# A change to a kernel

A Trainium2 kernel in Tile. Each change is traced through the code before it is run; then its result is given, and at the end why.

## The inputs

From the reference program:

~~~python
D_MODEL = 1024
BATCH = 1
SEQ = 512
DEPTH = 2
CHUNK = 64
D_PLE = 256
N_EVEN = (DEPTH + 1) // 2
N_ODD = DEPTH // 2
D_FF = 2816
A_HEADS = 8
A_KV_HEADS = 2
A_GROUP = A_HEADS // A_KV_HEADS
A_HEAD_DIM = 64
A_WIDTH = A_HEADS * A_HEAD_DIM
A_KV_WIDTH = A_KV_HEADS * A_HEAD_DIM
A_WINDOW = 128
A_PREV_CHUNKS = A_WINDOW // CHUNK
B_WIDTH = 512
B_BLOCKS = 8
B_BLOCK = B_WIDTH // B_BLOCKS
B_CONV = 4
RG_C = 8.0
AB_PROJ = A_WIDTH + 2 * A_KV_WIDTH + 2 * B_WIDTH
C_HEADS = 8
C_HEAD_DIM = 128
C_WIDTH = C_HEADS * C_HEAD_DIM
C_CONV = 4
C_PROJ = 4 * C_WIDTH + 2 * C_HEADS
DN_ALPHA = (2.0 * DEPTH) ** 0.25
DN_BETA = (8.0 * DEPTH) ** -0.25
LN_EPS = 1e-5
NORM_EPS = 1e-6
NEG = -1e30
kernel_name = 'hybrid_swa_rglru_gdn_deepnorm_macaron'
~~~

The reference program's inputs, by name, type and shape:

~~~text
x: float32 [1, 512, 1024]
p: float32 [2, 1, 512, 256]
ffn1_wg: float32 [2, 1024, 2816]
ffn1_wu: float32 [2, 1024, 2816]
ffn1_wd: float32 [2, 2816, 1024]
ffn2_wg: float32 [2, 1024, 2816]
ffn2_wu: float32 [2, 1024, 2816]
ffn2_wd: float32 [2, 2816, 1024]
ln_g: float32 [2, 3, 1024]
ln_b: float32 [2, 3, 1024]
ple_wg: float32 [2, 1024, 1024]
ple_bg: float32 [2, 1024]
ple_wp: float32 [2, 256, 1024]
ab_w_in: float32 [1, 1024, 1792]
a_sinks: float32 [1, 8]
b_conv_w: float32 [1, 4, 512]
b_conv_b: float32 [1, 512]
b_wa: float32 [1, 8, 64, 64]
b_ba: float32 [1, 512]
b_wx: float32 [1, 8, 64, 64]
b_bx: float32 [1, 512]
b_lam: float32 [1, 512]
ab_w_out: float32 [1, 1024, 1024]
c_w_in: float32 [1, 1024, 4112]
c_conv_w: float32 [1, 4, 3072]
c_a_log: float32 [1, 8]
c_dt_bias: float32 [1, 8]
c_norm_g: float32 [1, 128]
c_w_out: float32 [1, 1024, 1024]
~~~

## The kernel

This version passes the check below. Parts that the changes do not touch are left out, as marked.

~~~python
import numpy as np
import concourse.bass as bass
import concourse.bacc as bacc
import concourse.tile as tile
from concourse import mybir
from concourse.bass_utils import run_bass_kernel_spmd
F32 = mybir.dt.float32
F32R = mybir.dt.float32r
AF = mybir.ActivationFunctionType
ALU = mybir.AluOpType
AX = mybir.AxisListType
P = 128
T = 512
D = 1024
DFF = 2816
KD = D // P
MF = DFF // P
NB = T // P
FULL = slice(0, T)
HALVES = (slice(0, T // 2), slice(T // 2, T))
NSLOT = 8
HSLOT = 4
NRAW = 3
NTILES = 4 * 3 * KD * MF + 2 * (KD + 2) * KD + (14 + 8) * KD + 8 + (32 + 8) * KD
NUNITS = -(-NTILES // NSLOT)
ALPHA = float((2.0 * 2) ** 0.25)
LN_EPS = 1e-5
NORM_EPS = 1e-6
VCOLS = {}
def _vec_layout():
    n = 0
    for name, w in (("ln_g", 48), ("ln_b", 48), ("ple_bg", 16), ("b_conv_w", 16), ("b_conv_b", 4),
                    ("b_ba", 4), ("b_bx", 4), ("b_lam", 4), ("c_conv_w", 96), ("c_norm_g", 1),
                    ("a_sinks", 8), ("c_a_log", 8), ("c_dt_bias", 8)):
        VCOLS[name] = (n, w)
        n += w
    return n
NV = _vec_layout()
CID, CONE, CTRI, CMASK, CIC, CLEV = 0, 128, 256, 384, 512, 544
LEVELS = (1, 2, 4, 8, 16)
NCONST = CLEV + 32 * len(LEVELS)
NEG = -1e30
class Op:
    __slots__ = ("eng", "name", "a", "kw", "out", "ins")
    def __init__(self, eng, name, a, kw):
        self.eng, self.name, self.a, self.kw = eng, name, a, kw
        aps = [x for x in a if isinstance(x, bass.AP)]
        self.out = aps[0]
        self.ins = aps[1:] + [x for n, x in kw.items() if n != "accum_out" and isinstance(x, bass.AP)]
def cells(ap):
    name = ap.tensor.name
    dims = list(ap.ap)
    c0 = ap.offset % dims[0][0]
    c1 = c0 + sum((n - 1) * st for st, n in dims[1:])
    return [(name, c) for c in range(c0 // P, c1 // P + 1)]
class Eng:
    SETS = {AF.Silu: 1, AF.Exp: 2, AF.Gelu_apprx_tanh: 4, AF.Abs_reciprocal_sqrt: 8, AF.Sqrt: 16, AF.Tanh: 7, AF.Abs: 2}
    LAT = 0.13
    def __init__(self, e, kind, k):
        self.e, self.kind, self.k, self.t, self.set = e, kind, k, 0.0, 0
        self.l = Later(self)
    def __getattr__(self, name):
        return lambda *a, **kw: self.issue(Op(self, name, a, kw))
    def issue(self, op):
        getattr(self.e, op.name)(*op.a, **op.kw)
        ready = self.k.ready
        t = max(self.t, self.at(op))
        if self.kind == "PE":
            for c in cells(op.out):
                t = max(t, self.k.avail.get(c[0], 0.0))
        self.t = t + self.cost(op)
        for c in cells(op.out):
            ready[c] = self.t + self.LAT
        if "accum_out" in op.kw:
            for c in cells(op.kw["accum_out"]):
                ready[c] = self.t + self.LAT + 0.1
    def at(self, op):
        ready = self.k.ready
        return max([ready.get(c, 0.0) for x in op.ins for c in cells(x)] + [0.0])
    def cost(self, op):
# ... lines 81 to 87 left out
        if self.kind == "PE":
# ... lines 89 to 92 left out
            return 2 * max(0.107 * n / P, 0.000417 * w) + 0.004
        small = sum(1 for x in ins[1:] if x.shape[-1] == 1 and n > 1 and len(x.shape) == 2)
        if self.kind == "V":
            if op.name in ("tensor_scalar", "tensor_copy", "memset") and not psum:
# ... lines 97 to 100 left out
        if self.kind == "S":
            c = (0.053 if psum else 0.095) + 0.00083 * n + (0.093 if "accum_out" in kw else 0)
            c += 0.093 * sum(isinstance(kw.get(x), bass.AP) for x in ("scale", "bias"))
            if op.name == "activation":
# ... lines 105 to 113 left out
    def __init__(self, eng):
        self.eng = eng
    def __getattr__(self, name):
        return lambda *a, **kw: Op(self.eng, name, a, kw)
class Kern:
# ... lines 119 to 121 left out
        self.V, self.S = Eng(tc.nc.vector, "V", self), Eng(tc.nc.scalar, "S", self)
        self.G, self.PE = Eng(tc.nc.gpsimd, "G", self), Eng(tc.nc.tensor, "PE", self)
# ... lines 124 to 131 left out
    def name(self, s):
        self.cnt += 1
        return f"{s}{self.cnt}"
    def tl(self):
        return self.big.tile([P, T], F32, tag="T", name=self.name("t"))
    def quarters(self):
        t = self.tl()
        return [t[:, c * P:(c + 1) * P] for c in range(4)]
    def tiny(self, n=8):
        if n <= 8:
            return self.tpool.tile([P, 8], F32, tag="y", name=self.name("y"))[:, 0:n]
        return self.t32pool.tile([P, 32], F32, tag="y32", name=self.name("y"))[:, 0:n]
    def st32(self):
        return self.spool.tile([P, 32], F32, name=self.name("s"))
    def ps(self):
        self.until(lambda: self.banks)
        return self.take_bank()
    def take_bank(self):
        t = self.banks.pop(0)
        p_ = self.psp.tile([P, T], F32, tag="ps", name=self.name("ps"))
        self.avail[p_.tensor.name] = t
        return p_
    def bank(self, keep=2):
        while len(self.banks) <= keep:
            yield None
        return self.take_bank()
    def psfree(self, eng):
        self.banks.append(eng.t + 0.1)
    def col(self, name, i, n=1):
        c = VCOLS[name][0] + i
        return self.vec[:, c:c + n]
    def due_at(self, op, lag=0.4):
        ops = op if isinstance(op, list) else [op]
        eng = ops[0].eng
        t = max(eng.at(o) for o in ops)
        if eng is self.PE:
            return t + PELAG
        if t <= eng.t + 0.2:
            t = 0.0
        return max(t - 0.1, eng.t - lag)
    def tick(self):
        if self.ticking:
            return False
        self.ticking = True
        moved = False
        for g in list(self.gens):
            n = 0
            while n < 12:
                n += 1
                op = g[1]
                if op is not None:
                    if self.due_at(op) > self.PE.t:
                        break
                    for o in op if isinstance(op, list) else [op]:
                        o.eng.issue(o)
                    moved = True
                try:
                    g[1] = next(g[0])
                except StopIteration:
                    self.gens.remove(g)
                    moved = True
                    break
                if g[1] is None:
                    break
        self.ticking = False
        return moved
    def spawn(self, gen, prio=3):
        return self.enlist([gen, None, prio])
    def enlist(self, g):
        n = sum(1 for o in self.gens if o[2] <= g[2])
        self.gens.insert(n, g)
        return g
    def until(self, cond):
        n, t0 = 0, self.PE.t
        while not cond():
            if not self.tick():
                at = [self.due_at(g[1]) for g in self.gens if g[1] is not None]
                self.PE.t = max(self.PE.t + 0.02, min(at) if at else 0.0)
            n += 1
            assert n < 100000
        if DEBUG and self.PE.t > t0 + 0.5:
            import sys
            fr = sys._getframe(2)
            print(f"held at {t0:.1f} for {self.PE.t - t0:.1f} by {fr.f_code.co_name}:{fr.f_lineno}")
    def settle(self, *aps):
        at = max([self.ready.get(c, 0.0) for x in aps for c in cells(x)] + [0.0])
        while at > self.PE.t + 0.05:
            if not self.tick():
                nxt = [self.due_at(g[1]) for g in self.gens if g[1] is not None]
                self.PE.t = max(self.PE.t + 0.02, min([at] + nxt))
    def dma_unit(self, v):
        t = self.wraw.tile([P, NSLOT * P], F32, tag="wraw", name=self.name("wr"))
        self.nc.sync.dma_start(t, self.a["w"][v])
        self.raw[v] = t
        self.landing(t, 3.5)
    def splitter(self):
        while self.nsplit < 2 * NUNITS:
# ... lines 229 to 236 left out
            hi, lo = self.tl(), self.tl()
            yield self.S.l.copy(hi.bitcast(F32R), r)
            yield self.V.l.tensor_tensor(lo.bitcast(F32R), r, hi, ALU.subtract)
            self.units[v] = (hi, lo)
            self.nsplit += 1
    def w(self, desc):
        u, s = divmod(self.nslot, HSLOT)
        if s == 0:
            late = self.nsplit <= u + 2
            prio = 0 if late else 4
            if prio != self.split_gen[2] and self.split_gen in self.gens:
                self.gens.remove(self.split_gen)
                self.split_gen[2] = prio
                self.enlist(self.split_gen)
            self.until(lambda: u in self.units)
            self.units.pop(u - 1, None)
        self.order.append(desc)
        self.nslot += 1
        hi, lo = self.units[u]
        s = slice(s * P, (s + 1) * P)
        return hi[:, s].bitcast(F32R), lo[:, s].bitcast(F32R)
    def mm3(self, out, w, xh, xl, start, stop):
        wh, wl = w
        xh, xl = xh.bitcast(F32R), xl.bitcast(F32R)
        self.settle(wh, wl, xh)
        self.PE.matmul(out, wl, xh, start=start, stop=False)
        self.tick()
        self.PE.matmul(out, wh, xh, start=False, stop=False)
        self.tick()
        self.PE.matmul(out, wh, xl, start=False, stop=stop)
        self.tick()
    def landing(self, t, after=3.0):
        at = self.PE.t + after
        for c in cells(t):
            self.ready[c] = at
    def split(self, src):
        xh, xl = self.tl(), self.tl()
        yield self.S.l.copy(xh.bitcast(F32R), src)
        yield self.V.l.tensor_tensor(xl.bitcast(F32R), src, xh, ALU.subtract)
        return xh, xl
    def transposes(self, out, src, n=NB):
        return [self.PE.l.transpose(out[:, c * P:(c + 1) * P], src[:, c * P:(c + 1) * P], self.ident) for c in range(n)]
    def group(self, descs, x, nk=KD, halves=False):
        ps = [self.ps() for _ in descs]
        ws = {}
        for cs in (HALVES if halves else (FULL,)):
            for k in range(nk):
                xh, xl = x(k, cs)
                for m, (p_, d) in enumerate(zip(ps, descs)):
                    if (k, m) not in ws:
                        ws[k, m] = self.w(d(k))
# ... lines 288 to 291 left out
    def mtile(self, desc, x, nk=KD):
        p_ = self.ps()
        for k in range(nk):
            xh, xl = x(k, FULL)
            self.mm3(p_, self.w(desc(k)), xh, xl, k == 0, k == nk - 1)
        return p_
    def x(self, k, cs):
        half = 0 if cs.stop == T // 2 else 1
        self.until(lambda: self.napply[half] > k)
        return self.xh[k], self.xl[k]
    def h(self, k, cs):
        self.until(lambda: self.hs[k] is not None)
        return self.hs[k]
    def y(self, k, cs):
        self.until(lambda: self.ys[k] is not None)
        return self.ys[k]
# ... lines 308 to 311 left out
        def evac(j, pg, pu):
            t = self.tl()
            yield self.S.l.activation(t, pg, AF.Silu)
            self.psfree(self.S)
            yield self.V.l.tensor_tensor(t, t, pu, ALU.mult)
            self.psfree(self.V)
            self.hs[j] = yield from self.split(t)
# ... lines 319 to 327 left out
    def resid_ln(self, i, l, fac, desc, y, nk, ngroup, nhalf):
        S, V, G, PE = self.S, self.V, self.G, self.PE
# ... lines 330 to 333 left out
        def first(p_):
            yield V.l.scalar_tensor_tensor(xf[0], p_, fac, xf[0], ALU.mult, ALU.add)
            self.psfree(V)
            hi, lo = yield from self.split(xf[0])
            pc = yield from self.bank(0)
            yield [PE.l.matmul(pc, self.ones128, hi.bitcast(F32R), start=True, stop=False),
                   PE.l.matmul(pc, self.ones128, lo.bitcast(F32R), start=False, stop=True)]
            yield V.l.tensor_tensor(xf[0], xf[0], pc, ALU.subtract)
            st["q"], st["s"] = self.tl(), self.tl()
            for m in range(1, KD):
                yield V.l.scalar_tensor_tensor(xf[m], xf[m], ALPHA, pc, ALU.mult, ALU.subtract)
            self.psfree(V)
            yield S.l.activation(st["q"], xf[0], AF.Square)
            st["c"] = True
        def take(m, p_, cs, free, add):
            while not st["c"]:
                yield None
            yield V.l.scalar_tensor_tensor(xf[m][:, cs], p_[:, cs], fac, xf[m][:, cs], ALU.mult, ALU.add)
            if free:
                self.psfree(V)
            sq = self.tl()
            yield S.l.activation(sq[:, cs], xf[m][:, cs], AF.Square)
            a, s, q = xf[m][:, cs], st["s"][:, cs], st["q"][:, cs]
            yield add.l.tensor_tensor(s, xf[0][:, cs] if m == 1 else s, a, ALU.add)
            yield add.l.tensor_tensor(q, q, sq[:, cs], ALU.add)
            for half in range(2):
                if cs == FULL or cs == HALVES[half]:
# ... lines 361 to 363 left out
        else:
            ps = [self.mtile(desc(0), y, nk)]
        for m, p_ in enumerate(ps):
            self.spawn(first(p_) if m == 0 else take(m, p_, FULL, True, G), 1)
        for m in range(max(ngroup, 1), KD - nhalf):
            if m == KD - nhalf - 2 or nk == KD:
                self.ahead = 12 if nk == MF else 14
            self.spawn(take(m, self.mtile(desc(m), y, nk), FULL, True, G), 1)
        S.activation(self.tiny(1), self.epsln, AF.Abs_reciprocal_sqrt)
        ms = range(KD - nhalf, KD)
# ... lines 374 to 377 left out
        st["p"] = [self.ps() for _ in range(2)]
        for half, cs in enumerate(HALVES):
            for m in ms:
                for k in range(nk):
# ... lines 382 to 388 left out
    def tail(self, i, l, half, cs, st):
        S, V, PE = self.S.l, self.V.l, self.PE.l
# ... lines 391 to 394 left out
        for p_, a in ((p1, st["s"][:, cs]), (p2, st["q"][:, cs])):
            t = self.tl()
            hi, lo = t[:, 0:n].bitcast(F32R), t[:, n:T].bitcast(F32R)
            yield S.copy(hi, a)
            yield V.tensor_tensor(lo, a, t[:, 0:n], ALU.subtract)
            yield [PE.matmul(p_, self.ones1024, hi, start=True, stop=False),
                   PE.matmul(p_, self.ones1024, lo, start=False, stop=True)]
        c, d = self.tl(), self.tl()
        msq, w = c[:, 0:n], c[:, n:T]
        A, mA = d[:, 0:n], d[:, n:T]
        yield S.activation(msq, p1, AF.Square)
        yield V.tensor_tensor(w, p2, msq, ALU.subtract)
        yield S.activation(A, w, AF.Abs_reciprocal_sqrt, bias=self.epsln)
        yield S.activation(msq, A, AF.Square)
        yield V.scalar_tensor_tensor(msq, w, LN_EPS, msq, ALU.add, ALU.mult)
        yield V.scalar_tensor_tensor(A, msq, 3.0, A, ALU.subtract, ALU.mult)
        yield V.tensor_tensor(mA, p1, A, ALU.mult)
        if half:
# ... lines 413 to 415 left out
    def apply(self, i, l, half, cs, A, mA):
        S, V = self.S.l, self.V.l
# ... lines 418 to 421 left out
        for r in range(KD + 2):
            if r < KD:
                cc = (i * 3 + l) * KD + r
                us[r] = self.tl()
                yield S.activation(us[r][:, n:T], mA, AF.Identity, bias=self.col("ln_b", cc), scale=self.lgp[:, cc:cc + 1])
                yield V.scalar_tensor_tensor(us[r][:, 0:n], self.xf[r][:, cs], self.lgm[:, cc:cc + 1], A, ALU.mult, ALU.mult)
            if 0 <= r - 1 < KD:
                k = r - 1
                u = us.pop(k)
                yield V.tensor_tensor(self.xf[k][:, cs], u[:, 0:n], u[:, n:T], ALU.add)
                if half == 0:
                    self.xh[k], self.xl[k] = self.tl(), self.tl()
                yield S.copy(self.xh[k][:, cs].bitcast(F32R), self.xf[k][:, cs])
            if r >= 2:
                k = r - 2
                yield V.tensor_tensor(self.xl[k][:, cs].bitcast(F32R), self.xf[k][:, cs], self.xh[k][:, cs], ALU.subtract)
                self.napply[half] = k + 1
    def load_p(self, i):
        self.p = [None, None]
        raw = []
        for k in range(2):
            t = self.tl()
            self.nc.sync.dma_start(t, self.a["p"][i, k])
            self.landing(t, 6.0)
            raw.append(t)
        for k in range(2):
            self.p[k] = yield from self.split(raw[k])
    def ple(self, i):
        S, V = self.S.l, self.V.l
        last = i == 1
        new = [None] * KD
        def px(k, cs):
            self.until(lambda: self.p[k] is not None)
            return self.p[k]
        def evac(m, p_, pp):
            t = self.tl()
            yield S.activation(t, p_, AF.Tanh, bias=self.hbg[:, i * KD + m:i * KD + m + 1], scale=0.5)
            self.psfree(self.S)
            yield V.scalar_tensor_tensor(t, t, 1.0, pp, ALU.add, ALU.mult)
            self.psfree(self.V)
            yield V.scalar_tensor_tensor(self.xf[m], t, 0.5, self.xf[m], ALU.mult, ALU.add)
            if last:
                self.nc.sync.dma_start(self.a["out"][m], self.xf[m])
            else:
                new[m] = yield from self.split(self.xf[m])
        self.spawn(self.load_p(i), 2)
        first = self.group([lambda k, m=m: ("ple_wg", i, k, m) for m in range(4)], self.x, halves=True)
        for m in range(KD):
            p_ = first[m] if m < 4 else self.mtile(lambda k: ("ple_wg", i, k, m), self.x)
# ... lines 471 to 475 left out
        def x(k, cs):
            self.until(lambda: new[k] is not None)
            return new[k]
        self.x = x
    def softplus(self, x, n):
        S, V = self.S.l, self.V.l
        e, s, s2, p_, o = (self.tiny(n) for _ in range(5))
        yield S.activation(e, x, AF.Abs)
        yield S.activation(e, e, AF.Exp, scale=-1.0)
        yield V.tensor_scalar(s2, e, 2.0, None, ALU.add)
        yield V.reciprocal(s2, s2)
        yield V.tensor_tensor(s, e, s2, ALU.mult)
        yield V.tensor_tensor(s2, s, s, ALU.mult)
        yield V.tensor_scalar(p_, s2, 1.0 / 17, None, ALU.mult)
        for k in range(7, 0, -1):
            yield V.scalar_tensor_tensor(p_, p_, 1.0 / (2 * k + 1), s2, ALU.add, ALU.mult)
        yield V.scalar_tensor_tensor(p_, p_, 1.0, s, ALU.add, ALU.mult)
        yield V.tensor_scalar(o, x, 0.0, None, ALU.max)
        yield V.scalar_tensor_tensor(o, p_, 2.0, o, ALU.mult, ALU.add)
        return o
    def mixer_ab(self):
        S, V = self.S.l, self.V.l
# ... lines 498 to 509 left out
        def evac(m, p_):
            kind, j = m
            t = self.tl()
            yield S.copy(t, p_)
            self.psfree(self.S)
            if kind == "k":
                self.kt = t
            elif kind == "v":
                pv = yield from self.bank()
                yield self.transposes(pv, t)
                o = self.tl()
                yield S.copy(o, pv)
                self.psfree(self.S)
                self.vtok = o
            elif kind == "q":
# ... lines 525 to 528 left out
                while self.done[j] < 2:
                    yield None
                p_ = yield from self.bank()
                yield self.transposes(p_, self.on[j])
                self.ys[j] = yield from self.split(p_)
# ... lines 534 to 536 left out
        def go(m, p_):
            self.spawn(self.bx_evac(m[1], p_) if m[0] == "bx" else evac(m, p_), 3 if m[0] == "q" else 1)
        first = (("k", 0), ("v", 0), ("q", 0), ("bx", 0))
        for m, p_ in zip(first, self.group([din(m) for m in first], self.x, halves=True)):
            go(m, p_)
        self.spawn(self.rg_sqrt())
# ... lines 543 to 548 left out
    def attn(self, j, hh, q):
        S, V, PE = self.S.l, self.V.l, self.PE.l
        h = 4 * hh + j
        rows = slice(64 * hh, 64 * hh + 64)
        on = self.on[j]
        sink = self.col("a_sinks", h)
# ... lines 555 to 557 left out
        for pair in range(2):
            segs = [(0, 0, 128, 0), (1, 0, 256, 128)] if pair == 0 else [(2, 128, 384, 0), (3, 256, 512, 256)]
            n = 384 if pair == 0 else 512
            ps = yield from self.bank()
            yield [PE.matmul(ps[:, c0:c0 + k1 - k0], q[rows, b * P:(b + 1) * P], kt[rows, k0:k1], start=True, stop=True)
                   for b, k0, k1, c0 in segs]
            sc = self.tl()
            bias = self.bias[h]
            two = lambda t: t.rearrange("p (b k) -> p b k", b=2)
            if pair == 0:
                yield V.scalar_tensor_tensor(sc[:, 0:n], ps[:, 0:n], 0.125, bias[:, 0:n], ALU.mult, ALU.add)
            else:
                yield V.scalar_tensor_tensor(two(sc), two(ps), 0.125, bias[:, None, 128:384].to_broadcast([P, 2, 256]),
                                             ALU.mult, ALU.add)
            self.psfree(self.V)
            nm, rs, es, rd = (self.tiny(2) for _ in range(4))
            if pair == 0:
                for bi, (b, k0, k1, c0) in enumerate(segs):
                    yield V.tensor_reduce(nm[:, bi:bi + 1], sc[:, c0:c0 + k1 - k0], AX.X, ALU.max)
            else:
                yield V.tensor_reduce(nm, two(sc), AX.X, ALU.max)
            yield V.tensor_scalar(nm, nm, sink, -1.0, ALU.max, ALU.mult)
            for bi, (b, k0, k1, c0) in enumerate(segs):
                yield S.activation(sc[:, c0:c0 + k1 - k0], sc[:, c0:c0 + k1 - k0], AF.Exp, bias=nm[:, bi:bi + 1],
                                   accum_out=rs[:, bi:bi + 1])
            yield S.activation(es, nm, AF.Exp, bias=sink)
            yield V.tensor_tensor(rd, rs, es, ALU.add)
            yield V.reciprocal(rd, rd)
            pt = yield from self.bank()
            yield self.transposes(pt, sc, n // P)
            ptn = self.tl()
            yield S.copy(ptn[:, 0:n], pt[:, 0:n])
            self.psfree(self.S)
            while self.vtok is None:
                yield None
            po = yield from self.bank()
            ops = []
            for bi, (b, k0, k1, c0) in enumerate(segs):
                nk = (k1 - k0) // P
                for kb in range(nk):
# ... lines 598 to 603 left out
            yield V.tensor_tensor(dst, po[:, 0:128].rearrange("p (b f) -> p b f", b=2),
                                  rd[:, :, None].to_broadcast([P, 2, 64]), ALU.mult)
            self.psfree(self.V)
        self.done[j] += 1
    def conv(self, p_, cols, bias=None):
        S, V = self.S.l, self.V.l
        o = self.tl()
        if bias is None:
            yield S.activation(o, p_, AF.Identity, scale=cols[3])
        else:
            yield S.activation(o, p_, AF.Identity, bias=bias, scale=cols[3])
        for d in (1, 2, 3):
            yield V.scalar_tensor_tensor(o[:, d:T], p_[:, 0:T - d], cols[3 - d], o[:, d:T], ALU.mult, ALU.add)
        self.psfree(self.V)
        return o
    def bx_evac(self, t, p_):
        o = yield from self.conv(p_, [self.col("b_conv_w", j * 4 + t) for j in range(4)], self.col("b_conv_b", t))
        hi, lo = yield from self.split(o)
        self.rg[t] = [o, hi, lo]
    def gates(self, t):
        self.until(lambda: self.rg[t] is not None)
        x, xh, xl = self.rg[t]
        one = lambda k, cs: (xh, xl)
        pa = self.mtile(lambda k: ("b_wa", 0, 0, t), one, 1)
        px = self.mtile(lambda k: ("b_wx", 0, 0, t), one, 1)
        self.spawn(self.rg_lru(t, x, pa, px))
    def rg_lru(self, t, x, pa, px):
        S, V = self.S.l, self.V.l
        th, ti, w, e = self.tl(), self.tl(), self.tl(), self.tl()
        s2, s4 = self.sp2[:, t:t + 1], self.sp4[:, t:t + 1]
        yield S.activation(w, pa, AF.Tanh, bias=self.hba[:, t:t + 1], scale=0.5)
        self.psfree(self.S)
        yield S.activation(ti, px, AF.Tanh, bias=self.hbx[:, t:t + 1], scale=0.5)
        self.psfree(self.S)
        yield S.activation(th, w, AF.Tanh, bias=s2, scale=s2)
        yield S.activation(w, w, AF.Exp, bias=s4, scale=s4)
        yield V.scalar_tensor_tensor(ti, ti, 1.0, x, ALU.add, ALU.mult)
        yield V.tensor_scalar(w, w, 1.0, None, ALU.add)
        yield V.scalar_tensor_tensor(e, th, 1.0, w, ALU.add, ALU.mult)
        yield V.scalar_tensor_tensor(w, e, 4.0, w, ALU.subtract, ALU.mult)
        yield V.tensor_tensor(e, th, w, ALU.mult)
        yield V.tensor_scalar(e, e, 0.5, 1.0, ALU.mult, ALU.add)
        self.rg[t] = th
        self.sqrt += 1
# ... lines 648 to 650 left out
        yield V.scalar_tensor_tensor(th, th, -0.25, ti, ALU.mult, ALU.mult)
        yield V.tensor_tensor_scan(ti, e, th, 0.0, ALU.mult, ALU.add)
        while self.bg[t] is None or self.sqrt < 6:
            yield None
        yield V.tensor_tensor(ti, ti, self.bg[t], ALU.mult)
        self.ys[4 + t] = yield from self.split(ti)
    def rg_sqrt(self):
        S = self.S.l
        while self.sqrt < 4:
            yield None
        yield [S.activation(self.rg[t], self.rg[t], AF.Sqrt) for t in range(4)]
        self.sqrt = 5
        while any(b is None for b in self.bg):
            yield None
        yield [S.activation(b, b, AF.Gelu_apprx_tanh) for b in self.bg]
        self.sqrt = 6
    def mixer_c(self):
        S, V = self.S.l, self.V.l
# ... lines 669 to 671 left out
        self.ba_ready = False
        self.junk = self.tl()
        self.active = 0
        self.kqv = {}
        def evac(m, p_):
            kind, h = m
            if kind == "z":
                t = self.tl()
                yield S.activation(t, p_, AF.Silu)
                self.psfree(self.S)
                self.zs[h] = t
                return
            ti = {"q": 0, "k": 8, "v": 16}[kind] + h
            o = yield from self.conv(p_, [self.col("c_conv_w", j * 24 + ti) for j in range(4)])
            yield S.activation(o, o, AF.Silu)
            self.kqv[m] = o
        first = C_ORDER[:4]
        self.spawn(self.ba_proj())
        for h in range(8):
            self.spawn(self.gdn(h))
        for m, p_ in zip(first, self.group([din(m) for m in first], self.x, halves=True)):
            self.spawn(evac(m, p_), 1)
        for m in C_ORDER[4:]:
            self.spawn(evac(m, self.mtile(din(m), self.x)), 1)
        self.resid_ln(1, 1, 1.0, lambda m: (lambda k: ("c_out", 0, k, m)), self.y, KD, 4, 3)
    def ba_proj(self):
        S, V, G, PE = self.S.l, self.V.l, self.G.l, self.PE.l
        while self.napply[1] < KD:
            yield None
        pb = yield from self.bank()
        for c in range(NB):
            yield [PE.matmul(pb[:, c * 16:(c + 1) * 16], self.xf[k][:, c * P:(c + 1) * P], self.w16[:, k * 16:(k + 1) * 16],
                             start=k == 0, stop=k == KD - 1) for k in range(KD)]
        v3 = lambda t: t.rearrange("p (c h) -> p c h", c=NB)
        y3 = v3(pb[:, 0:64])
        beta, y, ea, g = self.st32(), self.tiny(32), self.tiny(8), self.tiny(32)
        yield S.activation(v3(beta), y3[:, :, 0:8], AF.Tanh, scale=0.5)
        yield V.tensor_scalar(beta, beta, 0.5, 0.5, ALU.mult, ALU.add)
        yield V.tensor_tensor(v3(y), y3[:, :, 8:16], self.col("c_dt_bias", 0, 8)[:, None, :].to_broadcast([P, NB, 8]), ALU.add)
        self.psfree(self.V)
        sp = yield from self.softplus(y, 32)
        yield S.activation(ea, self.col("c_a_log", 0, 8), AF.Exp)
        yield V.scalar_tensor_tensor(v3(g), v3(sp), -1.0, ea[:, None, :].to_broadcast([P, NB, 8]), ALU.mult, ALU.mult)
        pc = yield from self.bank()
        yield [PE.matmul(pc[:, 0:32], self.tri, g, start=True, stop=True),
               PE.matmul(pc[:, 32:64], self.ones, g, start=True, stop=True)]
        gc, ngc, negegc, egl, kdf = (self.st32() for _ in range(5))
        yield V.tensor_copy(gc, pc[:, 0:32])
        yield V.tensor_scalar(ngc, gc, -1.0, None, ALU.mult)
        yield V.tensor_tensor(kdf, pc[:, 32:64], gc, ALU.subtract)
        yield S.activation(egl, pc[:, 32:64], AF.Exp)
        self.psfree(self.S)
        yield S.activation(negegc, gc, AF.Exp)
        yield S.activation(kdf, kdf, AF.Exp)
        yield V.tensor_scalar(negegc, negegc, -1.0, None, ALU.mult)
        pt = yield from self.bank()
        yield PE.transpose(pt[0:32, 0:P], gc, self.ident)
        gt = self.tl()
        yield V.tensor_copy(gt[0:32, 0:P], pt[0:32, 0:P])
        self.psfree(self.V)
        gd = self.dpool.tile([32, P], F32, name="gcd")
        self.nc.gpsimd.dma_start(gd, gt[0:32, 0:P])
        self.landing(gd, 2.5)
        self.gcd = gd
        self.beta, self.ngc, self.negegc, self.egl, self.kdf = beta, ngc, negegc, egl, kdf
        self.ba_ready = True
    def gdn(self, h):
        S, V, G, PE = self.S.l, self.V.l, self.G.l, self.PE.l
        blk = lambda t, c: t[:, c * P:(c + 1) * P]
        b3 = lambda t: t.rearrange("p (c j) -> p c j", c=NB)
        hc = lambda t, c: t[:, c * 8 + h:c * 8 + h + 1]
        bc = lambda t: t.rearrange("p (c h) -> p c h", c=NB)[:, :, h:h + 1].to_broadcast([P, NB, P])
        while not self.ba_ready or self.active >= NACT or any((x, h) not in self.kqv for x in "kqv"):
            yield None
        self.active += 1
        t0 = self.PE.t
        k, q, v = (self.kqv.pop((x, h)) for x in "kqv")
        dt, egb = self.tl(), self.tl()
        self.nc.gpsimd.dma_start(b3(egb), self.gcd.rearrange("(c h) t -> h c t", c=NB)[h:h + 1].to_broadcast([P, NB, P]))
        self.landing(egb)
        junk, ss, rr = self.junk, self.tiny(8), self.tiny(8)
        pk = yield from self.bank()
        yield self.transposes(pk, k)
        for c in range(NB):
            yield S.activation(blk(junk, c), blk(pk, c), AF.Square, accum_out=ss[:, c:c + 1])
        pq = yield from self.bank()
        yield self.transposes(pq, q)
        for c in range(NB):
            yield S.activation(blk(junk, c), blk(pq, c), AF.Square, accum_out=ss[:, 4 + c:5 + c])
        self.psfree(self.S)
        yield V.tensor_scalar(ss, ss, NORM_EPS, None, ALU.add)
        yield G.tensor_tensor(rr, ss, self.mhalf, ALU.pow)
        pv = yield from self.bank()
        yield self.transposes(pv, v)
        vtok = self.tl()
        yield S.copy(vtok, pv)
        self.psfree(self.S)
        yield V.tensor_tensor(b3(dt), b3(egb), self.mask[:, None, :].to_broadcast([P, NB, P]), ALU.add)
        yield [S.activation(blk(dt, c), blk(dt, c), AF.Exp, bias=hc(self.ngc, c)) for c in range(NB)] + [
            S.activation(egb, egb, AF.Exp)]
        ktok = self.tl()
        yield V.tensor_tensor(b3(ktok), b3(pk), rr[:, 0:4, None].to_broadcast([P, NB, P]), ALU.mult)
        self.psfree(self.V)
        pn = yield from self.bank()
        yield self.transposes(pn, ktok)
        kn = self.tl()
        yield S.copy(kn, pn)
        self.psfree(self.S)
        kdec = self.tl()
        yield G.tensor_tensor(b3(kdec), b3(ktok), bc(self.kdf), ALU.mult)
        pN = yield from self.bank()
        yield [PE.matmul(blk(pN, c), blk(kn, c), blk(kn, c), start=True, stop=True) for c in range(NB)]
        N = self.tl()
        for c in range(NB):
            yield V.scalar_tensor_tensor(blk(N, c), blk(pN, c), hc(self.beta, c), blk(dt, c), ALU.mult, ALU.mult)
        self.psfree(self.V)
        U, Tt, Y, Y2 = self.quarters()
        lev = lambda s: self.lev[:, s * 32:(s + 1) * 32]
        c3 = lambda t: t.rearrange("p (c j) -> p c j", c=NB)
        N3 = b3(N)
        for b in range(4):
            r = slice(32 * b, 32 * b + 32)
            yield V.tensor_tensor(c3(U)[r], N3[r, :, r], lev(0)[r, None, :].to_broadcast([32, NB, 32]), ALU.mult)
        yield V.tensor_tensor(c3(U), c3(U), self.icomp[:, None, :].to_broadcast([P, NB, 32]), ALU.add)
        yield V.transpose(Tt, U)
        Uf, at = self.tl(), self.tl()
        yield G.memset(Uf, 0.0)
        pA = yield from self.bank()
        yield [PE.matmul(blk(pA, c), blk(kn, c), blk(q, c), start=True, stop=True) for c in range(NB)]
        pw = yield from self.bank()
        minis = [(slice(32 * b, 32 * b + 32), c, 32 * c) for c in range(NB) for b in range(4)]
        for s in range(1, len(LEVELS)):
            yield [PE.matmul(pw[r, o:o + 32], N3[r, c, r], Tt[r, o:o + 32], start=True, stop=True) for r, c, o in minis]
            yield V.tensor_tensor(c3(Y), c3(pw[:, 0:P]), lev(s)[:, None, :].to_broadcast([P, NB, 32]), ALU.mult)
            yield [PE.matmul(pw[r, P + o:P + o + 32], Y[r, o:o + 32], U[r, o:o + 32], start=True, stop=True)
                   for r, c, o in minis]
            if s == 1:
                yield V.tensor_tensor(at, pA, dt, ALU.mult)
                self.psfree(self.V)
            yield V.tensor_tensor(U, U, pw[:, P:2 * P], ALU.subtract)
            yield V.transpose(Tt, U)
        self.psfree(self.V)
        qg = egb
        Uf3 = b3(Uf)
        pairs = [(c, slice(o, o + 32), slice(o + 32, o + 64), slice(32 * c, 32 * c + 32)) for c in range(NB) for o in (0, 64)]
        pw = yield from self.bank()
        yield [PE.matmul(pw[g, cc], N3[f, c, g], Tt[f, cc], start=True, stop=True) for c, f, g, cc in pairs]
        Y = Y2
        yield [V.tensor_copy(Y[o + 32:o + 64, :], pw[o + 32:o + 64, 0:P]) for o in (0, 64)]
        yield [S.copy(Uf3[32 * b:32 * b + 32, :, 32 * b:32 * b + 32], c3(U)[32 * b:32 * b + 32]) for b in range(4)]
        yield [PE.matmul(pw[f, cc], Y[g, cc], U[g, cc], start=True, stop=True) for c, f, g, cc in pairs]
        yield [V.tensor_scalar(Uf3[o:o + 32, :, o + 32:o + 64], c3(pw[o:o + 32, 0:P]), -1.0, None, ALU.mult) for o in (0, 64)]
        self.psfree(self.V)
        lo, hi = slice(0, 64), slice(64, 128)
        pw = yield from self.bank()
        yield [PE.transpose(pw[lo, 64 * c:64 * c + 64], Uf3[lo, c, lo], self.ident[lo, lo]) for c in range(NB)]
        TA = self.tl()
        yield V.tensor_copy(TA[lo, 0:256], pw[lo, 0:256])
        self.psfree(self.V)
        pw = yield from self.bank()
        yield [PE.matmul(pw[hi, 64 * c:64 * c + 64], N3[lo, c, hi], TA[lo, 64 * c:64 * c + 64], start=True, stop=True)
               for c in range(NB)]
        yield V.tensor_copy(TA[hi, 0:256], pw[hi, 0:256])
        self.psfree(self.V)
        yield V.tensor_tensor(qg, q, egb, ALU.mult)
        pw = yield from self.bank()
        yield [PE.matmul(pw[lo, 64 * c:64 * c + 64], TA[hi, 64 * c:64 * c + 64], Uf3[hi, c, hi], start=True, stop=True)
               for c in range(NB)]
        yield V.tensor_scalar(Uf3[lo, :, hi], pw[lo, 0:256].rearrange("p (c j) -> p c j", c=NB), -1.0, None, ALU.mult)
        self.psfree(self.V)
        po = yield from self.bank()
        pw = yield from self.bank()
        st = None
        r_, vn, sa, sb = self.quarters()
        sso, rq = self.tiny(4), self.tiny(4)
        for c in range(NB):
            if c:
                yield PE.matmul(pw[:, 0:P], blk(kn, c), st, start=True, stop=True)
                r = r_
                yield V.scalar_tensor_tensor(r, pw[:, 0:P], hc(self.negegc, c), blk(vtok, c), ALU.mult, ALU.add)
            else:
                r = blk(vtok, 0)
            yield PE.matmul(pw[:, P:2 * P], blk(Uf, c), r, start=True, stop=True)
            yield V.tensor_scalar(vn, pw[:, P:2 * P], hc(self.beta, c), None, ALU.mult)
            if c:
                yield PE.matmul(blk(po, c), blk(qg, c), st, start=True, stop=False)
            if c < NB - 1:
                yield PE.matmul(pw[:, 2 * P:3 * P], blk(kdec, c), vn, start=True, stop=True)
                s2 = (sa, sb)[c % 2]
                if c:
                    yield V.scalar_tensor_tensor(s2, st, hc(self.egl, c), pw[:, 2 * P:3 * P], ALU.mult, ALU.add)
                else:
                    yield V.tensor_copy(s2, pw[:, 2 * P:3 * P])
                st = s2
            yield PE.matmul(blk(po, c), blk(at, c), vn, start=c == 0, stop=True)
            if c:
                yield S.activation(blk(junk, c - 1), blk(po, c - 1), AF.Square, accum_out=sso[:, c - 1:c])
        yield S.activation(blk(junk, 3), blk(po, 3), AF.Square, accum_out=sso[:, 3:4])
        self.psfree(self.S)
        ro, w = self.tiny(4), self.tiny(4)
        yield V.tensor_scalar(rq, rr[:, 4:8], float(P) ** -0.5, None, ALU.mult)
        yield V.tensor_tensor(w, sso, rq, ALU.mult)
        yield V.tensor_tensor(w, w, rq, ALU.mult)
        yield V.tensor_scalar(w, w, 1.0 / P, NORM_EPS, ALU.mult, ALU.add)
        yield G.tensor_tensor(ro, w, self.mhalf[:, 0:4], ALU.pow)
        yield V.tensor_tensor(ro, ro, rq, ALU.mult)
        on = self.tl()
        yield V.tensor_tensor(b3(on), b3(po), ro[:, :, None].to_broadcast([P, NB, P]), ALU.mult)
        self.psfree(self.V)
        self.active -= 1
        if DEBUG:
            print(f"chain {h} from {t0:.0f} to {self.PE.t:.0f}")
        while self.zs[h] is None:
            yield None
        pf = yield from self.bank()
        yield self.transposes(pf, on)
        yield V.scalar_tensor_tensor(on, pf, self.col("c_norm_g", 0), self.zs[h], ALU.mult, ALU.mult)
        self.psfree(self.V)
        self.ys[h] = yield from self.split(on)
    def run(self):
        tc, nc, a = self.tc, self.nc, self.a
        V = self.V
        from contextlib import ExitStack
        with ExitStack() as es:
            pool = lambda **kw: es.enter_context(tc.tile_pool(**kw))
# ... lines 897 to 907 left out
            r0 = self.wraw.tile([P, NSLOT * P], F32, tag="wraw", name="wr0")
# ... lines 909 to 923 left out
            self.vec = self.const.tile([P, NV], F32, name="vec")
            cst = self.const.tile([P, NCONST], F32, name="cst")
            self.w16 = self.const.tile([P, KD * 16], F32, name="w16")
            nc.gpsimd.dma_start(self.vec, a["vec"])
            nc.gpsimd.dma_start(cst, a["cst"])
            nc.gpsimd.dma_start(self.w16, a["w16"])
            self.ident, self.ones = cst[:, CID:CID + P], cst[:, CONE:CONE + P]
            self.tri, self.mask = cst[:, CTRI:CTRI + P], cst[:, CMASK:CMASK + P]
            self.icomp, self.lev = cst[:, CIC:CIC + 32], cst[:, CLEV:NCONST]
            o2 = self.const.tile([P, 2 * P], F32R, name="o2")
            self.ones128, self.ones1024 = o2[:, 0:P], o2[:, P:2 * P]
            sm = self.const.tile([P, 16], F32, name="sm")
            self.epsln, self.one, self.mhalf = sm[:, 0:1], sm[:, 1:2], sm[:, 8:16]
            der = self.const.tile([P, 128], F32, name="der")
            self.lgp = der[:, 72:120]
            self.lgm, self.hbg, self.hba, self.hbx = der[:, 0:48], der[:, 48:64], der[:, 64:68], der[:, 68:72]
            G = self.G
            G.memset(sm[:, 0:1], LN_EPS)
            G.memset(sm[:, 1:8], 1.0)
            G.memset(sm[:, 8:16], -0.5)
            self.napply = [0, 0]
            self.xh, self.xl = [None] * KD, [None] * KD
            self.split_gen = self.spawn(self.splitter(), 4)
            def split_x():
                for k in range(KD):
                    self.xh[k], self.xl[k] = yield from self.split(self.xf[k])
                    self.napply = [k + 1, k + 1]
            self.spawn(split_x())
            for _ in range(4):
                self.tick()
            V.tensor_scalar(self.ones128, self.ones, 1.0 / P, None, ALU.mult)
            V.tensor_scalar(self.ones1024, self.ones, 1.0 / D, None, ALU.mult)
            V.tensor_scalar(self.lgp, self.col("ln_g", 0, 48), 0.5, None, ALU.mult)
            V.tensor_scalar(self.lgm, self.col("ln_g", 0, 48), -0.5, None, ALU.mult)
            V.tensor_scalar(self.hbg, self.col("ple_bg", 0, 16), 0.5, None, ALU.mult)
            V.tensor_scalar(self.hba, self.col("b_ba", 0, 4), 0.5, None, ALU.mult)
            V.tensor_scalar(self.hbx, self.col("b_bx", 0, 4), 0.5, None, ALU.mult)
            nlam = self.tiny(4)
            V.tensor_scalar(nlam, self.col("b_lam", 0, 4), -1.0, None, ALU.mult)
            self.sp2, self.sp4 = der[:, 120:124], der[:, 124:128]
            def lam():
                sp = yield from self.softplus(nlam, 4)
                yield V.l.tensor_scalar(self.sp2, sp, 2.0, None, ALU.mult)
                yield V.l.tensor_scalar(self.sp4, sp, -4.0, None, ALU.mult)
            self.spawn(lam())
            for i in range(2):
                self.ffn(i, 1, 0)
                if i == 0:
                    self.mixer_ab()
                else:
                    self.mixer_c()
                self.ffn(i, 2, 2)
                self.ple(i)
            assert self.nslot == NTILES, (self.nslot, NTILES)
DEBUG = False
NACT = 3
PELAG = 0.0
NBIG = 93
AB_ORDER = (("bx", 1), ("q", 1), ("g", 0), ("bx", 2), ("q", 2), ("g", 1), ("bx", 3), ("q", 3), ("g", 2),
            ("bg", 0), ("g", 3), ("bg", 1), ("bg", 2), ("bg", 3))
ZLAG = 4
C_ORDER = []
for _h in range(8 + ZLAG):
    C_ORDER += [(x, _h) for x in "kqv" if _h < 8]
    C_ORDER += [("z", _h - ZLAG)] if _h >= ZLAG else []
def consts():
    c = np.zeros((P, NCONST), np.float32)
    i = np.arange(P)
    c[:, CID:CID + P] = np.eye(P)
    c[:, CONE:CONE + P] = 1.0
    c[:, CTRI:CTRI + P] = i[:, None] <= i[None, :]
    c[:, CMASK:CMASK + P] = np.where(i[:, None] <= i[None, :], 0.0, NEG)
    r, q = (i % 32)[:, None], np.arange(32)[None, :]
    c[:, CIC:CIC + 32] = r == q
    for n, s in enumerate(LEVELS):
        same = (r // (2 * s)) == (q // (2 * s))
        if s == 1:
            m = -1.0 * (same & (r % 2 == 0) & (q % 2 == 1))
        else:
            m = 1.0 * (same & (r % (2 * s) >= s) & (q % (2 * s) < s))
        c[:, CLEV + 32 * n:CLEV + 32 * (n + 1)] = m
    return c
def alibi():
    slopes = (2.0 ** (-np.arange(1, 9, dtype=np.float32))).astype(np.float32)
    q = np.arange(P)[:, None]
    own, prev = np.arange(P)[None, :], np.arange(P)[None, :] - P
    key = np.concatenate([own, prev, own], 1)
    cq, ck = q // 64, key // 64
    ok = (ck <= cq) & (ck >= cq - 2)
    dist = np.abs(q - key).astype(np.float32)
    return np.where(ok[None], -slopes[:, None, None] * dist[None], np.float32(NEG)).astype(np.float32)
def pack_tile(w, d):
    name, i, k, m = d
    rows = slice(k * P, (k + 1) * P)
    if name == "ab_in":
        kind, j = m
        a = w["ab_w_in"][0]
        if kind == "q":
            return np.concatenate([a[rows, j * 64:(j + 1) * 64], a[rows, (4 + j) * 64:(5 + j) * 64]], 1)
        c0 = {"k": 512, "v": 640, "bx": 768, "bg": 1280}[kind] + j * P
        return a[rows, c0:c0 + P]
    if name == "ab_out":
        a = w["ab_w_out"][0][:, m * P:(m + 1) * P]
        if k < 4:
            return np.concatenate([a[k * 64:(k + 1) * 64], a[(4 + k) * 64:(5 + k) * 64]], 0)
        return a[rows]
    if name == "c_in":
        kind, h = m
        c0 = {"q": 0, "k": 1024, "v": 2048, "z": 3072}[kind] + h * P
        return w["c_w_in"][0][rows, c0:c0 + P]
    if name == "c_out":
        return w["c_w_out"][0][rows, m * P:(m + 1) * P]
    if name in ("b_wa", "b_wx"):
        t = np.zeros((P, P), np.float32)
        t[0:64, 0:64] = w[name][0, 2 * m]
        t[64:, 64:] = w[name][0, 2 * m + 1]
        return t
    return w[name][i][rows, m * P:(m + 1) * P]
def build():
    nc = bacc.Bacc("TRN2", target_bir_lowering=False, num_devices=1)
    shapes = {"w": (NUNITS, P, NSLOT * P), "x": (KD, P, T), "p": (2, 2, P, T), "vec": (P, NV), "cst": (P, NCONST),
              "w16": (P, KD * 16), "bias": (8, P, 384)}
    a = {n: nc.dram_tensor(n, s, F32, kind="ExternalInput").ap() for n, s in shapes.items()}
    a["out"] = nc.dram_tensor("out", (KD, P, T), F32, kind="ExternalOutput").ap()
    order = []
    with tile.TileContext(nc) as tc:
        with tc.manual_schedule():
            Kern(tc, a, order).run()
    return nc, order
def kernel(**inputs):
    w = {n: np.asarray(v) for n, v in inputs.items()}
    nc, order = build()
    wall = np.zeros((NUNITS, P, NSLOT, P), np.float32)
    for n, d in enumerate(order):
        wall[n // NSLOT, :, n % NSLOT, :] = pack_tile(w, d)
    vec = np.zeros((P, NV), np.float32)
    def put(name, cols):
        c, n = VCOLS[name]
        assert cols.shape == (P, n), (name, cols.shape)
        vec[:, c:c + n] = cols
    feat = lambda v: v.reshape(-1, P).T
    for name in ("ln_g", "ln_b", "ple_bg", "b_conv_w", "b_conv_b", "b_ba", "b_bx", "b_lam", "c_conv_w", "c_norm_g"):
        put(name, feat(w[name]))
    for name in ("a_sinks", "c_a_log", "c_dt_bias"):
        put(name, np.broadcast_to(w[name].reshape(1, -1), (P, w[name].size)))
    w16 = w["c_w_in"][0][:, 4096:4112].reshape(KD, P, 16).transpose(1, 0, 2).reshape(P, KD * 16)
    arrays = {
        "w": wall.reshape(NUNITS, P, NSLOT * P),
        "x": np.ascontiguousarray(w["x"][0].T).reshape(KD, P, T),
        "p": np.ascontiguousarray(w["p"][:, 0].transpose(0, 2, 1)).reshape(2, 2, P, T),
        "vec": vec,
        "cst": consts(),
        "w16": np.ascontiguousarray(w16),
        "bias": alibi(),
    }
# ... lines 1079 to 1082 left out
~~~

## The check

Each version is built for the chip and then run in the instruction-level simulator with its race detector on. The run must end, and the outputs must be finite and agree with the reference within bounds. A version can fail by a data race, a semaphore race, a deadlock, NaN or inf, wrong values, a read of memory that it has not written, or a refusal by the build. The simulator fills memory that was never written with NaN and refuses most reads of bytes that still belong to an earlier tile. Tile gives a tile its slot at its first write; tiles of one tag take their slots in the order in which the code first writes them, while other ready work may be reordered; a deadlock over slots is found when the kernel is built.

## Change 1, to the kernel above

~~~diff
--- before.py
+++ after.py
@@ -752,14 +752,14 @@
         junk, ss, rr = self.junk, self.tiny(8), self.tiny(8)
         pk = yield from self.bank()
         yield self.transposes(pk, k)
-        for c in range(NB):
-            yield S.activation(blk(junk, c), blk(pk, c), AF.Square, accum_out=ss[:, c:c + 1])
-        pq = yield from self.bank()
-        yield self.transposes(pq, q)
-        for c in range(NB):
-            yield S.activation(blk(junk, c), blk(pq, c), AF.Square, accum_out=ss[:, 4 + c:5 + c])
-        self.psfree(self.S)
-        yield V.tensor_scalar(ss, ss, NORM_EPS, None, ALU.add)
+        k2, q2 = self.tl(), self.tl()
+        yield S.activation(k2, k, AF.Square)
+        yield S.activation(q2, q, AF.Square)
+        pw = yield from self.bank()
+        yield [PE.matmul(pw[:, n:n + 1], blk((k2, q2)[n // NB], n % NB), self.ones[:, 0:1], start=True, stop=True)
+               for n in range(2 * NB)]
+        yield V.tensor_scalar(ss, pw[:, 0:2 * NB], NORM_EPS, None, ALU.add)
+        self.psfree(self.V)
         yield G.tensor_tensor(rr, ss, self.mhalf, ALU.pow)
         pv = yield from self.bank()
         yield self.transposes(pv, v)
@@ -789,9 +789,10 @@
         lev = lambda s: self.lev[:, s * 32:(s + 1) * 32]
         c3 = lambda t: t.rearrange("p (c j) -> p c j", c=NB)
         N3 = b3(N)
-        for b in range(4):
-            r = slice(32 * b, 32 * b + 32)
-            yield V.tensor_tensor(c3(U)[r], N3[r, :, r], lev(0)[r, None, :].to_broadcast([32, NB, 32]), ALU.mult)
+        nt = self.tl()
+        Nd, Nh = nt[:, 0:P], nt[:, P:P + 64 * 4]
+        yield [S.copy(c3(Nd)[32 * b:32 * b + 32], N3[32 * b:32 * b + 32, :, 32 * b:32 * b + 32]) for b in range(4)]
+        yield V.tensor_tensor(c3(U), c3(Nd), lev(0)[:, None, :].to_broadcast([P, NB, 32]), ALU.mult)
         yield V.tensor_tensor(c3(U), c3(U), self.icomp[:, None, :].to_broadcast([P, NB, 32]), ALU.add)
         yield V.transpose(Tt, U)
         Uf, at = self.tl(), self.tl()
@@ -799,17 +800,28 @@
         pA = yield from self.bank()
         yield [PE.matmul(blk(pA, c), blk(kn, c), blk(q, c), start=True, stop=True) for c in range(NB)]
         pw = yield from self.bank()
-        minis = [(slice(32 * b, 32 * b + 32), c, 32 * c) for c in range(NB) for b in range(4)]
-        for s in range(1, len(LEVELS)):
-            yield [PE.matmul(pw[r, o:o + 32], N3[r, c, r], Tt[r, o:o + 32], start=True, stop=True) for r, c, o in minis]
-            yield V.tensor_tensor(c3(Y), c3(pw[:, 0:P]), lev(s)[:, None, :].to_broadcast([P, NB, 32]), ALU.mult)
-            yield [PE.matmul(pw[r, P + o:P + o + 32], Y[r, o:o + 32], U[r, o:o + 32], start=True, stop=True)
-                   for r, c, o in minis]
-            if s == 1:
+        def lohi(t, s):
+            v = t.rearrange("p (b g two s) -> p b g two s", two=2, s=s, g=16 // s)
+            return v[:, :, :, 0, :], v[:, :, :, 1, :]
+        minis = [(slice(32 * b, 32 * b + 32), slice(2 * pr, 2 * pr + 2), slice(32 * pr, 32 * pr + 32))
+                 for pr in range(NB // 2) for b in range(4)]
+        Uh, Y = U[:, 0:64], Y[:, 0:64]
+        gs = lambda t, s: t.rearrange("p (c g s) -> p c g s", c=NB, s=s)
+        yield [S.copy(gs(Nh[:, 64 * n:64 * n + 64], s), lohi(Nd, s)[1]) for n, s in enumerate(LEVELS[1:])]
+        for n in range(1, len(LEVELS)):
+            tlo, thi = lohi(Tt, LEVELS[n])
+            nh = Nh[:, 64 * n - 64:64 * n]
+            yield V.transpose(gs(Uh, LEVELS[n]), thi)
+            yield [PE.matmul(pw[r, cc], nh[r, cc], tlo[r, c2], start=True, stop=True) for r, c2, cc in minis]
+            yield V.tensor_tensor(Y.rearrange("p (c j) -> p c j", c=2), pw[:, 0:64].rearrange("p (c j) -> p c j", c=2),
+                                  lev(n)[:, None, :].to_broadcast([P, 2, 32]), ALU.mult)
+            yield [PE.matmul(pw[r, 64 + cc.start:64 + cc.stop], Uh[r, cc], Y[r, cc], start=True, stop=True)
+                   for r, c2, cc in minis]
+            if n == 1:
                 yield V.tensor_tensor(at, pA, dt, ALU.mult)
                 self.psfree(self.V)
-            yield V.tensor_tensor(U, U, pw[:, P:2 * P], ALU.subtract)
-            yield V.transpose(Tt, U)
+            yield V.tensor_tensor(tlo, tlo, gs(pw[:, 64:128], LEVELS[n]), ALU.subtract)
+        yield V.transpose(U, Tt)
         self.psfree(self.V)
         qg = egb
         Uf3 = b3(Uf)
@@ -1000,7 +1012,7 @@
         if s == 1:
             m = -1.0 * (same & (r % 2 == 0) & (q % 2 == 1))
         else:
-            m = 1.0 * (same & (r % (2 * s) >= s) & (q % (2 * s) < s))
+            m = r // s == q // s
         c[:, CLEV + 32 * n:CLEV + 32 * (n + 1)] = m
     return c
 def alibi():
~~~

### Trace

1. Hunks in order.
 - Hunk 1 (norms): drops the Squares over `pk`/`pq` into `junk` and the `pq` transposes. It adds SBUF tiles `k2`, `q2` (tag T), one bank `pw`, eight one-column matmuls against `self.ones[:, 0:1]`, and a Vector read of `pw[:, 0:8]` into `ss`.
 - Hunk 2: adds `nt` (tag T), with `Nd` = columns 0:128 and `Nh` = 128:384. Scalar copies fill `Nd`; one masked product replaces four.
 - Hunk 3: rewrites the level loop on packed 64-column operands. `Uh` aliases `U[:, 0:64]`, `Tt` is updated in place, and `U` is rebuilt at the end.
 - Hunk 4: changes the masks for s > 1 to `r // s == q // s`.

2. Norm values. `k` holds features on partitions and tokens on columns, since its transposes gave tokens on partitions. For n=0, the stationary operand is `blk(k2, 0)` [128,128] and the moving one is a [128,1] column of ones. Out[token] is then the sum over features of k squared, in `pw[:, 0:1]`. For n=3 it is block 3 of `k2`; for n=4, block 0 of `q2`; for n=7, block 3 of `q2`. This matches `rr[:, 0:4]` for k and `rr[:, 4:8]` for q.

3. Do eight `start=True` matmuls in one bank erase each other? The Trainium skill's page on PSUM says that `first_mm` clears bits, not data, and each column is a complete group. Columns 0..7 stay intact. `ones` comes from the `cst` load, and all eight columns are written on 128 partitions before `ss` reads them. The Vector engine has a single PSUM input there.

4. Bank accounting. Before, `pk` and `pq` were taken, one was returned after the Squares, and the other after `ktok`. Now `pk` and `pw` are taken, `self.psfree(self.V)` returns one after the `ss` operation, and the same return follows `ktok`. The number held matches, and the last reader of `pw` is a Vector operation issued before the return.

5. `junk` loses its early writes. Its later uses are only outputs of Square activations, with results taken through `accum_out=sso`. No read of unwritten bytes arises.

6. `Nd`. For b=0 the copy takes partitions 0:32, columns 0:32 of all four chunks, shape [32,4,32]; for b=3 it takes partitions 96:128, columns 96:128. The four cover all 128 partitions and 128 columns. `lev(0)` is the same mask per partition as before, so `U` has the same value. `Tt` then takes its transpose before `Uh` overwrites `U`.

7. `Nh`. At s=2, `lohi` views 128 columns as b=4, g=8, two=2, s=2; its hi half is [P,4,8,2], 64 elements. At s=16 it is [P,4,1,16]. Four slices 64n fill 256 columns exactly: 128+256=384, inside 512. The loop reads `Nh[:, 64 * n - 64:64 * n]` for n=1..4, the slice written for the same LEVELS[n].

8. Is the packed transpose right? `thi` streams 64 elements per partition, two 32×32 blocks. Block pr holds chunks 2pr and 2pr+1, 16 hi columns each. The result is Uh[(c',hi), 32pr+y] = Tt[y,hi] = U[hi,y]. For pr=0 rows 0..15 of each quadrant belong to chunk 0, rows 16..31 to chunk 1. Both shapes are [P,4,g,s], and all is 4-byte data in SBUF. Whether the builder's transpose takes strided multi-dimensional operands is not printed, and the Trainium skill does not say; the stream length is a multiple of 32.

9. First product, b=0, pr=0: stationary `nh[0:32, 0:32]`, moving `tlo[0:32, 0:2]`, which is 2×g×s=32 columns. Out[(c',hi),(c'',lo)] is the sum over k of N_{c'}[k,hi]·U_{c''}[lo,k]. Cross-chunk blocks are unwanted. The mask at s=2 keeps r//2==q//2; row index 16c'+2g+s makes this the same chunk and same pair. At s=16 it keeps r//16==q//16, chunk equality only. The result is (U N)[lo,hi] in the right blocks, matching what the old lower-left mask selected. The diagonal of N cannot enter, since k lies in lo and the column in hi.

10. Second product: stationary `Uh[r, cc]`, moving `Y[r, cc]`. Out[y,(c,lo)] is the sum over hi of U[hi,y]·(U N)[lo,hi], that is (U N U)[lo,y]. The subtraction from Tt[y,lo]=U[lo,y] is the old update transposed. For pr=1 the output columns are 96:128, and `gs(pw[:, 64:128], s)` maps them to chunks 2 and 3. The hi rows of U need no update at this level.

11. Could `Uh` or `Y` be stale or overwritten early? Next level's transpose writes `U[:, 0:64]` after the preceding level's second matmuls read it, a dependency on overlapping tile accesses that the framework follows. `tlo` changes only after `thi` was transposed and the first product read it. Matmuls cover columns 0:64 and 64:128 on all four quadrants, so no PSUM byte is read unwritten.

12. Row tiles in one bank. Both old and new minis pair row tile b with column tile b, hence quadrant b. The PSUM page puts its row-tile collision in one bank × quadrant; here two different row tiles never share a quadrant. Vector reads of `pw` follow the matmuls through tracked dependencies.

13. After the loop `V.transpose(U, Tt)` restores U[lo,y] for 128 columns. The pair stage reads `Tt[f, cc]` and `U[g, cc]`, both final, and writes into `Y2`, which was left full width. `psfree` for `pA` at n==1 and for `pw` after the loop are both kept.

14. Legality and limits. The in-place subtraction has one PSUM input and three free dimensions, within a 3-D pattern. The mask booleans become 0.0 or 1.0 in a float32 array, and cross-chunk products are finite before masking.

15. Slots of tag T. `k2` and `q2` die at the norm matmuls, when the chain has few tiles. `nt` adds one tile per chain beside q, dt, egb, vtok, kn, kdec, N, the quarters, Uf and at, and dies before TA and the second quarters. With NACT=3 that is about three more against NBIG=93. The splitter's gate and other live totals are partly left out, so exhaustion is not shown.

16. Weighing: the algebra, masks, bank returns and coverage close. The riskiest new access is the strided transpose `V.transpose(gs(Uh, LEVELS[n]), thi)`; its order is closed by the matching [P,4,g,s] shapes and the two 32-element blocks. Residual risks are a refusal of that operand form and slot pressure. A pass is forecast.

Verdict before the run: it passes the check (chance of passing: 77 in 100).

### Result

The version passed the check.

## Why change 1 passed

A near version was refused by the build:

~~~text
AssertionError: matmul: the stationary operand (lhsT) lowers to [[512, 32], [128, 2], [4, 8], [1, 2]], which must be a [K, M] pattern with exactly one free dimension (got 4 dims including the partition dim); slice or rearrange lhsT so its free dims merge (the compiler back end: "RHS AP can only have one free dimension")
  line 296, in mtile: self.mm3(p_, self.w(desc(k)), xh, xl, k == 0, k == nk - 1)
  line 265, in mm3: self.tick()
  line 186, in tick: o.eng.issue(o)
  line 65, in issue: getattr(self.e, op.name)(*op.a, **op.kw)
~~~

From that version to this one:

~~~diff
--- before.py
+++ after.py
@@ -790,7 +790,8 @@
         c3 = lambda t: t.rearrange("p (c j) -> p c j", c=NB)
         N3 = b3(N)
-        for b in range(4):
-            r = slice(32 * b, 32 * b + 32)
-            yield V.tensor_tensor(c3(U)[r], N3[r, :, r], lev(0)[r, None, :].to_broadcast([32, NB, 32]), ALU.mult)
+        nt = self.tl()
+        Nd, Nh = nt[:, 0:P], nt[:, P:P + 64 * 4]
+        yield [S.copy(c3(Nd)[32 * b:32 * b + 32], N3[32 * b:32 * b + 32, :, 32 * b:32 * b + 32]) for b in range(4)]
+        yield V.tensor_tensor(c3(U), c3(Nd), lev(0)[:, None, :].to_broadcast([P, NB, 32]), ALU.mult)
         yield V.tensor_tensor(c3(U), c3(U), self.icomp[:, None, :].to_broadcast([P, NB, 32]), ALU.add)
         yield V.transpose(Tt, U)
@@ -803,21 +804,22 @@
             v = t.rearrange("p (b g two s) -> p b g two s", two=2, s=s, g=16 // s)
             return v[:, :, :, 0, :], v[:, :, :, 1, :]
-        minis = [(slice(32 * b, 32 * b + 32), b, slice(2 * pr, 2 * pr + 2), slice(32 * pr, 32 * pr + 32))
+        minis = [(slice(32 * b, 32 * b + 32), slice(2 * pr, 2 * pr + 2), slice(32 * pr, 32 * pr + 32))
                  for pr in range(NB // 2) for b in range(4)]
         Uh, Y = U[:, 0:64], Y[:, 0:64]
+        gs = lambda t, s: t.rearrange("p (c g s) -> p c g s", c=NB, s=s)
+        yield [S.copy(gs(Nh[:, 64 * n:64 * n + 64], s), lohi(Nd, s)[1]) for n, s in enumerate(LEVELS[1:])]
         for n in range(1, len(LEVELS)):
             tlo, thi = lohi(Tt, LEVELS[n])
-            nhi = lohi(N, LEVELS[n])[1].rearrange("p (c b) g s -> p c b g s", b=4)
-            gs = lambda t: t.rearrange("p (c g s) -> p c g s", c=NB, s=LEVELS[n])
-            yield V.transpose(gs(Uh), thi)
-            yield [PE.matmul(pw[r, cc], nhi[r, c2, b], tlo[r, c2], start=True, stop=True) for r, b, c2, cc in minis]
+            nh = Nh[:, 64 * n - 64:64 * n]
+            yield V.transpose(gs(Uh, LEVELS[n]), thi)
+            yield [PE.matmul(pw[r, cc], nh[r, cc], tlo[r, c2], start=True, stop=True) for r, c2, cc in minis]
             yield V.tensor_tensor(Y.rearrange("p (c j) -> p c j", c=2), pw[:, 0:64].rearrange("p (c j) -> p c j", c=2),
                                   lev(n)[:, None, :].to_broadcast([P, 2, 32]), ALU.mult)
             yield [PE.matmul(pw[r, 64 + cc.start:64 + cc.stop], Uh[r, cc], Y[r, cc], start=True, stop=True)
-                   for r, b, c2, cc in minis]
+                   for r, c2, cc in minis]
             if n == 1:
                 yield V.tensor_tensor(at, pA, dt, ALU.mult)
                 self.psfree(self.V)
-            yield V.tensor_tensor(tlo, tlo, gs(pw[:, 64:128]), ALU.subtract)
+            yield V.tensor_tensor(tlo, tlo, gs(pw[:, 64:128], LEVELS[n]), ALU.subtract)
         yield V.transpose(U, Tt)
         self.psfree(self.V)
~~~

The place most easily broken is the stationary operand of the first product in the level loop. Only the hi columns of two chunks are wanted there, and in `N` they lie scattered. The near version passed them straight from `N` as `nhi[r, c2, b]`. The message prints that operand as `[[512, 32], [128, 2], [4, 8], [1, 2]]`: 32 partitions, two chunks 128 apart, eight groups 4 apart, two elements each. That is the first level, s = 2. The traceback does not name the line, but only `nhi` has these steps. The deciding rule comes from the message: lhsT must have exactly one free dimension.

The passing version first gathers the columns. `S.copy(c3(Nd)...)` takes the diagonal blocks, and `S.copy(gs(Nh[:, 64 * n:64 * n + 64], s), lohi(Nd, s)[1])` lays 64 hi columns side by side per level. Then `nh[r, cc]` is 32 partitions by 32 adjacent columns. `Uh[r, cc]` is contiguous as well. The scattered `tlo[r, c2]` remains, but as the moving operand, and it built.

The values hold because `r // s == q // s` removes cross-chunk and cross-group blocks, and because the second product gives (U N U)[lo,y], the transposed form of the old update. The bank count is unchanged: two taken, one returned after `ss`, one after `ktok`.

The trace in hindsight. Steps 9 and 10 decided the values and step 4 the banks. Steps 7 and 9 formed the packed `nh[0:32, 0:32]` but never asked why it must be packed. The one-free-dimension rule for a stationary operand, which ended the near version, is missing, so the forecast did not test the nearest failure. Step 8 left open whether `V.transpose` accepts strided [P,4,g,s] operands; the result settles that the build accepts them and the simulated values hold. Step 15 rested partly on left-out lines (the splitter's gate); the build found no slot deadlock. Behaviour on a chip: not run.

To carry over. When a matmul is narrowed to selected columns, write out the stationary operand's lowered pattern and check that its free dimensions merge into one; a gather copy into a packed tile is what secures that here.
